# A change to a kernel

A Trainium2 kernel in Tile. Each change is traced through the code before it is run; then its result is given, and at the end why.

## The inputs

From the reference program:

~~~python
D_MODEL = 1024
BATCH = 1
SEQ = 256
DEPTH = 2
CTX_LEN = 256
GRID_W = 64
N_HEADS = 8
QK_NOPE_DIM = 128
QK_ROPE_DIM = 64
V_HEAD_DIM = 128
Q_LORA_RANK = 256
KV_LORA_RANK = 256
ROPE_BASE = 10000.0
Q_BLOCK = 128
MLA_SCALE = (QK_NOPE_DIM + QK_ROPE_DIM) ** -0.5
MLA_WIDTH = N_HEADS * V_HEAD_DIM
S5_WIDTH = 1024
S5_GROUP = 16
S5_GROUPS = S5_WIDTH // S5_GROUP
S5_STATE = 64
DT_MIN = 1e-3
DT_MAX = 1e-1
D_FF = 2816
FFN_RESIDUAL_WEIGHT = 0.5
N_ADA = 9
EPS = 1e-6
IN_SPLITS = (Q_LORA_RANK, KV_LORA_RANK, QK_ROPE_DIM, S5_WIDTH, D_MODEL)
IN_COLS = Q_LORA_RANK + KV_LORA_RANK + QK_ROPE_DIM + S5_WIDTH + 2 * D_MODEL
kernel_name = "hybrid_mla_s5_macaron_dit"
~~~

The reference program's inputs, by name, type and shape:

~~~text
x: float32 [1, 256, 1024]
c: float32 [1, 1024]
ctx: float32 [1, 256, 1024]
c_ctx: float32 [1024]
ada_w: float32 [2, 1024, 9216]
ada_b: float32 [2, 9216]
norm_pre: float32 [2, 3, 1024]
norm_post: float32 [2, 3, 1024]
ffn_w_gate: float32 [2, 2, 1024, 2816]
ffn_w_up: float32 [2, 2, 1024, 2816]
ffn_w_down: float32 [2, 2, 2816, 1024]
w_in: float32 [2, 1024, 3648]
q_norm: float32 [2, 256]
w_uq: float32 [2, 256, 1536]
kv_norm: float32 [2, 256]
w_ukv: float32 [2, 256, 2048]
w_o_mla: float32 [2, 1024, 1024]
s5_a_re: float32 [2, 2, 64, 64]
s5_a_im: float32 [2, 2, 64, 64]
s5_log_dt: float32 [2, 2, 64]
s5_b_re: float32 [2, 2, 64, 64, 16]
s5_b_im: float32 [2, 2, 64, 64, 16]
s5_c_re: float32 [2, 2, 64, 16, 64]
s5_c_im: float32 [2, 2, 64, 16, 64]
s5_d: float32 [2, 1024]
glu_w: float32 [2, 1024, 1024]
glu_b: float32 [2, 1024]
w_o_s5: float32 [2, 1024, 1024]
w_out: float32 [2, 1024, 1024]
~~~

## The kernel

This version passes the check below. Parts that the changes do not touch are left out, as marked.

~~~python
import heapq
from collections import defaultdict, deque
from contextlib import ExitStack, contextmanager
import numpy as np
import concourse.bass as bass
import concourse.tile as tile
from concourse import mybir
F32 = mybir.dt.float32
F32R = mybir.dt.float32r
I32 = mybir.dt.int32
AF = mybir.ActivationFunctionType
ALU = mybir.AluOpType
PSUM = bass.MemoryType.PSUM
DRAM = bass.MemoryType.DRAM
L = 2
D = 1024
TOK = 512
NB = 8
FF_SEGS = (5, 5, 4, 4, 4)
LEAD = 4
# ... lines 21 to 32 stand in the diff
def _ap(t, extra, dims):
    return t.strided(extra, dims)
def _f(t):
    return t.bitcast(F32)
def _ffn_plan():
    segs, b0 = [], 0
    for n in FF_SEGS:
        segs.append(list(range(b0, b0 + n)))
        b0 += n
    plan = [("gu", 0, b) for b in segs[0]]
    for i in range(1, len(segs)):
        lead = segs[i][:1] if i < len(segs) - 1 else segs[i]
        plan += [("gu", i, b) for b in lead]
        plan.append(("dn", i - 1, None))
        plan += [("gu", i, b) for b in segs[i][len(lead):]]
    plan.append(("dn", len(segs) - 1, None))
    return segs, plan
class View:
    def __init__(self, root, arr, dt):
# ... lines 52 to 57 left out
    def rearrange(self, pattern, **sizes):
        left, right = pattern.split("->")
        groups, inner = [], None
        for w in left.replace("(", " ( ").replace(")", " ) ").split():
# ... lines 62 to 66 left out
            elif inner is None:
# ... lines 68 to 71 left out
        for n, st, names in zip(self.arr.shape, self.arr.strides, groups):
            known = 1
            for w in names:
                known *= sizes.get(w, 1)
            for w in reversed(names):
                k = sizes.get(w, n // known)
# ... lines 78 to 84 left out
    def to_broadcast(self, shape):
        return View(self.root, np.broadcast_to(self.arr, shape), self.dt)
    def strided(self, extra, dims):
        arr = np.lib.stride_tricks.as_strided(
            self.root.base.reshape(-1)[self.offset() + extra:], [self.arr.shape[0]] + [n for _, n in dims],
            [self.arr.strides[0]] + [st for st, _ in dims])
# ... lines 91 to 95 left out
    def extent(self):
        p, c = divmod(self.offset(), self.root.cols)
        key = c, self.arr.shape[1:], self.arr.strides[1:]
        if key not in MASKS:
            at = np.array([c])
            for n, st in zip(*key[1:]):
                at = (at[:, None] + st * np.arange(n if st else 1)).reshape(-1)
# ... lines 103 to 116 left out
class Root:
    def __init__(self, cols, dt, tag=None, name=None, held=None):
# ... lines 119 to 122 left out
        self.uses, self.left, self.live, self.until, self.users = [], 0, held is not None, 0, []
        self.groups = []
    def held(self):
        if self.tile is None:
# ... lines 127 to 130 left out
class Scratch:
    def __init__(self, ap, key):
        self.ap, self.key = ap, key
    def __getitem__(self, idx):
        key = self.key
        for i in idx if isinstance(idx, tuple) else (idx,):
            if isinstance(i, int):
                key += (i,)
            elif i.start is not None and i.stop is not None and i.stop - i.start == 512:
# ... lines 140 to 153 left out
class Engine:
    def __init__(self, rec, name, code):
        self.rec, self.name, self.code = rec, name, code
    def __getattr__(self, method):
        return lambda *a, **kw: self.rec.record(self, method, a, kw)
class Recorder:
    CROSS, DMA_IN, DMA_OUT = 150, 650, 1000
    LATENCY = {("PE", "PE"): 0, ("PE", "DVE"): 196, ("PE", "ACT"): 197, ("PE", "POOL"): 224, ("PE", "SP"): 190,
               ("DVE", "DVE"): 127, ("DVE", "PE"): 202, ("ACT", "ACT"): 153, ("ACT", "PE"): 230}
    SPARE = {"slot": 8}
    TABLE, TILE = 1283, 90
    TABLES = {AF.Silu: 1, AF.Sigmoid: 2, AF.Exp: 3, AF.Gelu_apprx_tanh: 4}
    def __init__(self, tc):
        self.tc = tc
        nc = tc.nc
        self.tensor, self.vector = Engine(self, "tensor", "PE"), Engine(self, "vector", "DVE")
# ... lines 170 to 174 left out
    def tag(self, name, pool, cols, bufs):
        self.tags[name] = Tag(name, pool, cols, bufs)
# ... lines 177 to 180 left out
    def lasting(self, tile, shape, dt):
# ... lines 182 to 184 left out
        return View(r, r.base.reshape(shape), dt)
    @contextmanager
    def aside(self, late, pace=0.0, lazy=False):
        old = self.shift, self.side, self.pace, self.lazy
        self.shift, self.side, self.pace, self.lazy = self.shift + late, True, pace, lazy
        yield
# ... lines 191 to 193 left out
    def cost(self, eng, method, a, kw):
        out = a[0]
        n = int(np.prod(out.shape[1:])) if isinstance(out, View) else 0
        if method == "dma_start":
            return 1038 if eng == "POOL" else 525
        if eng == "PE":
            lhs, rhs = (a[1], a[2]) if method == "matmul" else (a[1], a[2])
            passes = 1 if rhs.dt != F32 else 4 if method == "matmul" else 2
            m = max(lhs.shape[-1], 32)
            if m < 128:
                return 28 + max(n, m) * passes * m / 307.2
            return 2.5 + max(n * passes / 2.4, 53.3 * min(passes, 2) * (1 if method == "transpose" else 2))
        if eng == "ACT":
            ptr = sum(isinstance(kw.get(k), View) for k in ("bias", "scale"))
            return 155 + 0.714 * n + 60 * ptr
        if eng == "POOL":
            return 150 + 2.1 * n
        if method in ("tensor_scalar", "memset", "tensor_copy"):
# ... lines 212 to 217 stand in the diff
    def record(self, engine, method, a, kw):
        op = Op()
        op.eng, op.name = engine.code, method
        op.call = engine.name, method, a, kw
        op.dur = self.cost(engine.code, method, a, kw)
        if engine.code == "DVE":
            self.shift += self.pace * op.dur
            self.spent += self.pace * op.dur
        op.key = self.now + self.shift
        op.preds, op.succs, op.roots, op.n = {}, [], [], 0
        op.bytes = 0
        if method == "dma_start":
            v = a[0] if isinstance(a[0], View) else a[1]
            op.bytes = 4 * int(np.prod(v.shape))
            d = a[1] if isinstance(a[0], View) else a[0]
            d = d.ap if isinstance(d, Scratch) else d
            if d.ap[-1][0] != 1 or d.ap[-1][1] < 128:
                op.bytes *= 2
        views = [(v, False) for v in a[1:]] + [(v, k == "accum_out") for k, v in kw.items()] + [(a[0], True)]
# ... lines 237 to 241 left out
        if engine.code == "PE":
            starts = kw.get("start", True)
            before = a[0].root.groups
            for o in before if starts else before[:1]:
                if o is not op:
# ... lines 247 to 249 left out
        if engine.code == "ACT" and method == "activation":
            op.mode = self.TABLES.get(a[2], 0)
        elif engine.code == "PE":
            op.mode = 1 if a[1].shape[-1] <= 32 else 2
        op.lazy = self.lazy
        op.main = engine.code == "PE" and not self.side
# ... lines 256 to 259 left out
    def touch(self, op, v, write):
# ... lines 261 to 263 left out
        for u in root.uses:
            o, w, q0, q1, k = u
            over = q0 < p1 and p0 < q1 and k & m
            if over and (write or w) and o is not op:
# ... lines 268 to 272 left out
        if root.tag is not None and root not in op.roots:
# ... lines 274 to 284 left out
    def schedule(self):
        ops = self.ops
        for i, op in enumerate(ops):
# ... lines 288 to 298 left out
        for op in ops:
            for r in op.roots:
                if r.users[0] is op:
# ... lines 302 to 307 left out
        engines = ["PE", "DVE", "ACT", "POOL", "SP"]
# ... lines 309 to 318 left out
        pull = dict(dict.fromkeys(engines, 0), ACT=TABLE_PULL, PE=TILE_PULL)
        order, t, left = [], 0.0, len(ops)
        self.front = 0.0
        def retry(g, i):
            op = g.parked.pop(i, None)
            if op is not None:
                heapq.heappush(ready[op.eng], (op.key, i, op))
        def wake(g):
            if g.bufs:
                for _, i in heapq.nsmallest(6, ((op.key, i) for i, op in g.parked.items())):
                    retry(g, i)
            retry(g, self.head)
        while left:
            while releases and releases[0][0] <= t:
# ... lines 333 to 339 left out
            for e in engines:
# ... lines 341 to 344 left out
                while w and w[0][0] <= t:
                    _, k, i, op = heapq.heappop(w)
                    heapq.heappush(z if op.lazy else r, (k, i, op))
                while z and z[0][0] <= self.front:
                    heapq.heappush(r, heapq.heappop(z))
                op, aside = None, []
                while r and r[0][0] <= self.front + WINDOW:
                    k, i, o = heapq.heappop(r)
                    if op is not None and k > op.key + pull[e]:
                        aside.append((k, i, o))
                        break
                    if op is not None and o.mode not in (0, mode[e]):
                        aside.append((k, i, o))
                        continue
                    if op is None and o.mode not in (0, mode[e]):
                        lack = self.lacks(o)
                        if lack is None:
                            op = o
                        else:
                            lack.tag.parked[i] = o
                        continue
                    lack = self.lacks(o)
                    if lack is None:
                        if op is not None:
                            aside.append((op.key, op.preds, op))
                        op = o
                        break
# ... lines 372 to 378 stand in the diff
                if op is None:
                    continue
                self.allot(op, retry)
                extra = 0
                if op.mode not in (0, mode[e]):
                    extra = self.TABLE if e == "ACT" else self.TILE if op.mode == 2 else 0
                    mode[e] = op.mode
                moved = True
                left -= 1
                op.start = t
                free[e] = op.end = t + op.dur + extra
                if op.bytes:
                    dma = max(dma, op.end + self.DMA_IN + 1000 * (e == "POOL")) + op.bytes / 360.0
                    op.end = dma
                if op.main:
                    self.front = max(self.front, op.key)
                order.append(op)
                op.done = True
                if op.preds == self.head:
                    while self.head < len(ops) and ops[self.head].done:
# ... lines 399 to 406 left out
                for s in op.succs:
                    lat = self.DMA_OUT if op.bytes else self.LATENCY.get((op.eng, s.eng), self.CROSS)
# ... lines 409 to 427 left out
    def lacks(self, op):
        for r in op.roots:
            if not r.live:
                g = r.tag
                same = sum(not q.live and q.tag is g for q in op.roots)
                if len(g.bufs) < same or r.lo > self.head and (
                        g.held[self.head:r.lo].max() + same > g.size
                        or op.key > self.front + SOON and len(g.bufs) < same + self.SPARE.get(g.name, 0)
                        or op.lazy and op.key > self.front and len(g.bufs) < same + LAZY_SPARE.get(g.name, 0)):
# ... lines 437 to 448 left out
    def emit(self):
        real = lambda v: v.real() if isinstance(v, View) else v.ap if isinstance(v, Scratch) else v
        for op in self.schedule():
            engine, method, a, kw = op.call
            getattr(getattr(self.tc.nc, engine), method)(*[real(v) for v in a], **{k: real(v) for k, v in kw.items()})
class Trunk:
    def __init__(self, tc, ctx, io):
        self.rec = self.nc = Recorder(tc)
        self.io = io
        pool = lambda name, **kw: ctx.enter_context(tc.tile_pool(name=name, bufs=1, **kw))
        self.cp = pool("consts")
        self.xp = pool("resid")
        self.bp = pool("blocks")
        self.pp = pool("psum", space=PSUM)
        self.dp = pool("scratch", space=DRAM)
        self.n = 0
        self.fillers = []
        r = self.rec
        r.tag("slot", self.bp, 512, SLOTS)
        r.tag("half", self.bp, 256, HALVES)
        r.tag("row", self.bp, 128, ROWS)
        r.tag("acc", self.pp, 512, 7)
        r.tag("raw", self.bp, 512, self.RAW)
        r.tag("whi", self.bp, 512, self.SPL)
        r.tag("wlo", self.bp, 512, self.SPL)
        r.tag("adr", self.bp, 128, 2)
        r.tag("tt", self.bp, 1024, 1)
# ... lines 476 to 481 stand in the diff
    def blk(self, n=512, dt=F32, name="b"):
        if name == "rs":
            return self.rec.tile("row", 128, dt, name)[:, 0:n]
        if n <= 256 and name in TEMPS:
            return self.rec.tile("half", 256, dt, name)[:, 0:n]
        return self.rec.tile("slot", 512, dt, name)[:, 0:n]
    sblk = blk
    def sm(self, n, dt=F32, tag="sm"):
        return self.rec.tile(tag, n, dt, tag)
    def acc(self):
        return self.rec.tile("acc", 512, F32, "acc")
    aux = acc
    def add_filler(self, gen, interval, delay=0.0, late=0, pace=0.0, lazy=False):
        self.fillers.append([self.rec.now + delay, interval, gen, late, pace, lazy])
    def tick(self):
        for f in list(self.fillers):
            while f[0] <= self.rec.now:
                self.rec.spent = 0.0
                with self.rec.aside(f[0] - self.rec.now + f[3], *f[4:]):
                    d = next(f[2], 0)
# ... lines 502 to 504 left out
                f[0] += (f[1] if d is None else d) + self.rec.spent
    def drain(self, gen=None):
        for f in list(self.fillers):
            if gen is None or f[2] is gen:
                with self.rec.aside(0):
                    for _ in f[2]:
# ... lines 511 to 513 left out
    def set_stream(self, items):
        self.chunks = [(src[:, c:min(c + 512, n)], min(512, n - c), side)
                       for src, n, side in items for c in range(0, n, 512)]
        self.count = [-(-n // 512) for _, n, _ in items]
# ... lines 518 to 540 left out
    def gemm(self, out, w, rhs, u0=0):
        for k, r in enumerate(rhs):
            self.mm3(out, w, u0 + k, r, k == 0, k == len(rhs) - 1)
    def split(self, src, n=512, hi=None, lo=None, scale=None):
        hi = self.blk(n, F32R, "hi") if hi is None else hi
        lo = self.blk(n, F32R, "lo") if lo is None else lo
# ... lines 547 to 561 left out
    def rsqrt(self, v):
        nc = self.nc
        n = v.shape[-1]
        y, w, z = (self.blk(n, name="rs") for _ in range(3))
# ... lines 566 to 575 left out
    def rstd(self, r, width, n=1):
        v = self.blk(64 * n, name="rs")
        self.nc.vector.tensor_scalar(v, self.region(r, n), 1.0 / width, EPS, op0=ALU.mult, op1=ALU.add)
        return self.rsqrt(v)
    def spread(self, p, y):
        p = self.aux()[:, 0:256] if p is None else p
        for j in range(4):
            self.nc.tensor.matmul(p[:, 64 * j:64 * j + 64], self.ident[:, 32 * j:32 * j + 1].to_broadcast([128, 128]),
                                  y, start=True, stop=True)
        return p
    def squares(self, src):
        q = self.blk(256, name="sq")
        self.nc.scalar.activation(self.flat(q) if len(src.shape) == 3 else q, src, AF.Square)
        return q
    def close(self, l, s, i, h, po, fast, last=False):
# ... lines 591 to 596 left out
        xy = self.blk(256, name="sq")
        e = self.nc.vector if fast else self.nc.gpsimd
        e.tensor_tensor(self.flat(xy), self.part(self.x[i][:], h), po, op=ALU.mult)
        self.stat(3 * h + 1, G2[:, c:c + 1].to_broadcast([128, 32]), q)
        self.stat(3 * h + 2, G[:, c:c + 1].to_broadcast([128, 32]), xy)
    ADA_AHEAD = 4
    def ada_gen(self, units):
        nc = self.nc
        halves = [(l, m, h) for l, m in units for h in range(2)]
        halves[1:3] = halves[2], halves[1]
        pieces = [(*x, kt) for x in halves for kt in range(8)]
        tiles = {}
        nxt = 0
        def load(upto):
            nonlocal nxt
            while nxt < min(upto, len(pieces)):
                l, m, h, kt = pieces[nxt]
                w = self.rec.tile("slot", 512, F32, "aw")
                c = m * 1024 + h * 512
                nc.sync.dma_start(w, self.io["ada_w"][l, kt * 128:(kt + 1) * 128, c:c + 512])
                tiles[nxt] = w
                nxt += 1
        tail = []
        def finish(l, m, h, row):
            tp = self.aux()[:, 0:128]
            nc.tensor.transpose(tp, row, self.ident)
            c = m * 8 + h * 4
            nc.vector.tensor_tensor(_ap(self.mods[l], c * 2, [[2, 4], [1, 2]]), _ap(tp, 0, [[32, 4], [1, 2]]),
                                    _ap(self.adab, l * 72 + c, [[1, 4], [0, 2]]), op=ALU.add)
            if h == 1:
                self.have[l, m] = True
        for i, (l, m, h, kt) in enumerate(pieces):
            load(i + 1)
            if kt == 2 and tail:
                finish(*tail.pop())
            c = 0
            w = tiles.pop(i)
            for j in range(4):
                nc.tensor.matmul(self.misc[32 * j:32 * j + 32, c:c + 128], self.silu[:, kt, :],
                                 w[:, j * 128:(j + 1) * 128], start=False, stop=False, skip_group_check=True)
            if kt == 7:
                row = self.sm(128, tag="adr")
                nc.scalar.activation(row, self.misc[:, c:c + 128], AF.Copy)
                nc.scalar.activation(self.misc[:, c:c + 128], self.zeros, AF.Copy)
                tail.append((l, m, h, row))
# ... lines 642 to 653 stand in the diff
        o = A.rearrange("p (b r) -> p b r", r=2)
        for b in (slice(0, 4), slice(4, 8)):
            nc.vector.tensor_scalar(o[:, b], v[:, b], 1.0, None, op0=ALU.add)
            nc.vector.tensor_tensor(o[:, b], o[:, b], g[:, b], op=ALU.mult)
# ... lines 658 to 665 stand in the diff
        o = G.rearrange("p (b r) -> p b r", r=2)
        nc.vector.tensor_tensor(o, v, g, op=ALU.mult)
        if weight != 1.0:
            nc.vector.tensor_scalar(G, G, weight, None, op0=ALU.mult)
        G2 = self.const([128, 16], name="cG2")
        nc.vector.tensor_tensor(G2, G, G, op=ALU.mult)
        self.gcoef[l, s] = G, G2
    def lead(self, nrm, evac):
        for h in (1,) if nrm.xonly else (0, 1):
            for j in range(LEAD // 2):
                ws = [self.wget(), self.wget()]
                bank = self.acc()
                for k in range(NB):
                    if j == 0:
                        with self.rec.ahead(URGENT):
                            nrm.block(h, k)
                    rhs = tuple(self.part(t, h) for t in nrm.h[k])
                    for i in range(2):
# ... lines 684 to 686 left out
    def fill_ada(self, n):
        for _ in range(n):
            if next(self.ada, 0) == 0:
                return
    def gated(self, sg, pg, pu, out):
        nc = self.nc
        nc.scalar.activation(sg, pg, AF.Silu)
# ... lines 694 to 696 left out
    def ffn(self, l, f, xonly, nrm, nxt):
# ... lines 698 to 704 left out
        def evac(h, j, bank):
            if j not in g:
                g[j] = self.blk(n, F32R, "hi"), self.blk(n, F32R, "lo")
            sg = self.flat(self.blk(256, name="sg"))
# ... lines 709 to 711 left out
        for kind, si, b in plan[LEAD // 2:]:
            if kind == "gu":
# ... lines 714 to 717 left out
                g[b] = self.blk(n, F32R, "hi"), self.blk(n, F32R, "lo")
                self.gated(self.blk(n, name="sg"), pg, pu_, g[b])
# ... lines 720 to 725 left out
            for ob in range(NB):
# ... lines 727 to 732 left out
                if si == 0:
                    y[ob] = self.blk(n, name="y")
# ... lines 735 to 740 left out
        for h in ((1,) if xonly else (0, 1)):
            u = 0
            for ob in range(NB):
# ... lines 744 to 752 left out
                self.close(l, s, ob, h, yv, ob > 5, out.pre is None)
# ... lines 754 to 757 left out
    def mixer(self, l, last, nrm, nxt):
# ... lines 759 to 770 left out
        self.add_filler(s5, 2200.0)
# ... lines 772 to 776 left out
        def evac(hf, j, bank):
            for i in range(2):
                b = 2 * j + i
                if hf == 0:
                    ut[b] = self.blk(name="u")
# ... lines 782 to 788 left out
        for b in range(LEAD, NB):
# ... lines 790 to 792 left out
            ut[b] = self.blk(name="u")
# ... lines 794 to 796 left out
        def lora(rhs, nn, gcol, r0):
            raw = []
            for b in range(2):
# ... lines 800 to 802 left out
                r = self.blk(nn, name="lr")
# ... lines 804 to 826 left out
        kr = self.blk(name="kr")
# ... lines 828 to 833 left out
        for j in range(2):
            for b in range(NB):
# ... lines 836 to 838 left out
                sg = self.blk(n, name="sg")
# ... lines 840 to 843 left out
        def reload(j, b):
            t = self.blk(n, name="sgr")
# ... lines 846 to 850 left out
        def load_y(b):
            yv, uv = self.blk(n, name="ys"), self.blk(n, name="ur")
# ... lines 853 to 883 left out
        for b in range(NB):
# ... lines 885 to 887 left out
            sg = self.blk(n, name="sg")
            nc.scalar.activation(sg, p[:, 0:n], AF.Sigmoid, bias=self.gb[:, l * 8 + b:l * 8 + b + 1], scale=1.0)
# ... lines 890 to 907 left out
        y = [self.blk(n, name="y") for _ in range(NB)]
# ... lines 909 to 934 left out
    def rope(self, t):
# ... lines 936 to 938 left out
        r = self.blk(256, name="rp")
# ... lines 940 to 942 left out
    def attention(self, l, xo, cq, ckv, krh, krl):
# ... lines 944 to 947 left out
        def project_q(g):
# ... lines 949 to 956 left out
            r = self.blk(n, name="qr")
            nc.scalar.activation(r, p, AF.Copy)
            self.rope(r[:, x0:x0 + 256])
            st = [self.blk(n, F32R, "qs") for _ in range(2)]
# ... lines 961 to 997 left out
        def softmax(p, nk):
            mx, ss = self.sm(1, tag="mx"), self.sm(1, tag="ss")
            nc.vector.tensor_reduce(mx, p, axis=mybir.AxisListType.X, op=ALU.max)
            nc.vector.tensor_scalar(mx, mx, -SCALE, None, op0=ALU.mult)
            e = self.blk(nk, name="pr")
            nc.scalar.activation(e, p, AF.Exp, bias=mx, scale=SCALE, accum_out=ss)
# ... lines 1004 to 1007 left out
        def scores(qs, kv, j):
            out = {}
            for half in parts:
                nk = 512 if half else 256
                for t in range(2):
                    p = self.acc()[:, 0:nk]
                    c0 = (x0 if half else 0) + t * 128
                    score(p, qs, kv, j, slice(c0, c0 + 128), nk)
                    out[half, t] = softmax(p, nk)
            return out
        def apply(hd, kv, j, pr):
            vv = kv[1]
            oh_, ol_ = self.blk(n, F32R, "ohi"), self.blk(n, F32R, "olo")
            o[hd] = (oh_, ol_)
            for half in parts:
                npair = 2 if half else 1
                pt = []
                for kp in range(npair):
                    p = self.acc()
                    for i in range(2):
                        for t in range(2):
                            c = (kp * 2 + i) * 128
                            nc.tensor.transpose(p[:, i * 256 + t * 128:i * 256 + (t + 1) * 128],
                                                pr[half, t][:, c:c + 128], self.ident)
# ... lines 1032 to 1044 left out
                else:
                    oh, ol = self.part(oh_, half), self.part(ol_, half)
# ... lines 1047 to 1071 left out
    def s5_tables(self, l):
        nc = self.nc
        v = nc.vector
        W = 192
        prm, prm2 = self.sblk(2 * W, name="prm"), self.sblk(W, name="prm")
        nc.sync.dma_start(prm, self.io["s5p"][l, :, 0:2 * W])
        nc.sync.dma_start(prm2, self.io["s5p"][l, :, 2 * W:3 * W])
        are, aim, ldt = prm[:, 0:W], prm[:, W:2 * W], prm2
        tt = [self.sblk(512, name="ta") for _ in range(8)]
        T = [t[:, i * W:(i + 1) * W] for t in tt for i in range(2)][:15]
        x, th, kf, r, q, tw, em, ex, u, u2, s, c, sh, omc, sn = T
# ... lines 1083 to 1085 left out
        yield
# ... lines 1087 to 1099 left out
        yield
# ... lines 1101 to 1114 left out
        yield
# ... lines 1116 to 1120 left out
        cs, nr, ni, f1, f2, inv = kf, r, q, u, u2, s
        v.tensor_scalar(cs, omc, -1.0, 1.0, op0=ALU.mult, op1=ALU.add)
        v.tensor_tensor(nr, em, cs, op=ALU.mult)
# ... lines 1124 to 1129 left out
        yield
# ... lines 1131 to 1139 left out
        v.tensor_tensor(abr, ex, cs, op=ALU.mult)
        abi = ni
        yield
# ... lines 1143 to 1148 left out
        pc, ps = [cs[:, A]], [sn[:, A]]
        for i in range(8):
            w = self.sm(64, tag="phw")
# ... lines 1152 to 1156 left out
        yield
        def ladder(cols):
# ... lines 1159 to 1163 left out
            for m, (a, b) in zip((1, 2, 4), cols):
                bb = [t.unsqueeze(2).to_broadcast([128, 64, m]) for t in (a, b)]
# ... lines 1166 to 1170 left out
        yield
        E["hi"] = ladder([(pc[6 + i], ps[6 + i]) for i in range(3)])
        yield
        X = {}
        tmp = [self.sblk(512, name="xt") for _ in range(2)]
        V = lambda t: t.rearrange("p (c j) -> p c j", j=8)
        def powers(re, im, cr, ci, i0):
# ... lines 1178 to 1183 left out
            for m in (1, 2, 4):
                k = min(m, 8 - i0 - m)
                bb = [t[:, :, i0 + m - 1:i0 + m].to_broadcast([128, 64, k]) for t in (Rv, Iv)]
# ... lines 1187 to 1189 left out
        for d in range(2):
# ... lines 1191 to 1196 left out
            yield
        re, im = self.sblk(512, name="fr"), self.sblk(512, name="fi")
        powers(re, im, abr[:, A], abi[:, A], 1)
        yield
        fo = (self.sblk(512, name="fo"), self.sblk(512, name="fo"))
        fb = [t[:, A].unsqueeze(2).to_broadcast([128, 64, 8]) for t in (f1, f2)]
# ... lines 1203 to 1208 left out
        yield
    def s5_build(self, l):
        nc = self.nc
        v = nc.vector.tensor_tensor
        if self.s5t is None:
            yield from self.s5_tables(l)
# ... lines 1215 to 1229 left out
        def load(b):
            t = [self.sblk(k, name="pa") for k in (512, 512, 256)]
            for i, k in enumerate((512, 512, 256)):
                nc.sync.dma_start(t[i], self.io["s5b"][l, b, :, i * 512:i * 512 + k])
# ... lines 1234 to 1236 left out
        for b in range(NB):
            ec, es, w1, w2 = (self.sblk(512, name="e") for _ in range(4))
            hi = [_ap(t, 64 * b, [[8, 8], [1, 8], [0, 8]]) for t in E["hi"]]
            lo = [_ap(t, 64 * b, [[8, 8], [0, 8], [1, 8]]) for t in E["lo"]]
            for o, (x1, y1, x2, y2), op, w in ((ec, (hi[0], lo[0], hi[1], lo[1]), ALU.subtract, w1),
# ... lines 1242 to 1246 left out
                yield
            for i, t in enumerate((ec, es)):
                later(1, lambda i=i, t=t, b=b: nc.gpsimd.dma_start(
                    self.stg[l][b][:, 4096 + 512 * i:4608 + 512 * i], t))
        for b in range(NB):
# ... lines 1252 to 1255 left out
            for d in range(2):
                gs = [t[:, d * 64 + 8 * b:d * 64 + 8 * b + 8].unsqueeze(2).to_broadcast([128, 8, 16]) for t in (g1, g2)]
# ... lines 1258 to 1267 left out
            yield
# ... lines 1269 to 1271 left out
            def kernels(PT, half, stg=stg, kp=kp, c0=c0):
                for j in (2 * half, 2 * half + 1):
                    def mm(col, n, ops):
                        for i, (d, gi, rhs) in enumerate(ops):
# ... lines 1276 to 1282 left out
                for d in range(2):
                    o = 2048 + d * 1024 + half * 512
# ... lines 1285 to 1289 left out
            for half in range(2):
                PT = {}
                for d in range(2):
                    P, W = self.sblk(512, name="P"), self.sblk(512, name="PW")
                    g0 = 8 * b + 4 * half
                    cs = [_ap(t, d * 128 + 64 * half, [[16, 4], [0, 8], [1, 16]]) for t in (pa[:, 256:512], pc)]
# ... lines 1296 to 1300 left out
                    v(pv, xs[0], cs[0], op=ALU.mult)
                    v(wv, xs[1], cs[1], op=ALU.mult)
                    v(P, P, W, op=ALU.add)
                    PT[d] = P
                    if d == 1:
                        later(3, lambda PT=PT, half=half, f=kernels: f(PT, half))
                    step()
                    yield
            later(5, kout)
            V = lambda t: t.rearrange("p (a s c) -> p a s c", a=4, s=8)
            for d in range(2):
# ... lines 1312 to 1316 left out
                for ri, (x1, y1, x2, y2, op) in enumerate(((fr, br, fi, bi, ALU.subtract), (fr, bi, fi, br, ALU.add))):
# ... lines 1318 to 1330 left out
                    yield
        while queue:
            step()
            yield
    def s5_run(self, l, xo):
# ... lines 1336 to 1342 left out
        def load_m(b):
            t = [self.sblk(512, name="m1l") for _ in range(6)]
# ... lines 1345 to 1348 left out
        def load_p(b):
            t = [self.sblk(512, name="pl") for _ in range(4)]
# ... lines 1351 to 1362 left out
        def readout_x(b, X, uc, pf, tt):
            py = self.aux()
            for gi in range(8):
                a, g2 = gi // 2, gi % 2
                half, gg = gi // 4, gi % 4
                q = slice(32 * gg, 32 * gg + 32)
                ops = ((pf[half], gg * 128, X[g2][:, a * 128 + k0:a * 128 + 64]),
                       (pf[2 + half], gg * 128, X[g2][:, a * 128 + 64:a * 128 + 96]),
                       (tt, gi * 128, uc[:, gi * 64 + k0:gi * 64 + 64]))
                for i, (w, c, xs) in enumerate(ops):
                    nc.tensor.matmul(py[q, half * 128:half * 128 + 128], xs, w[:, c:c + 128], start=(i == 0),
                                     stop=(i == 2))
            yt = self.blk(256, name="yt")
# ... lines 1376 to 1379 left out
        def readout(b, X, uc, pf, tt):
# ... lines 1381 to 1383 left out
            for gi in range(8):
                a, g2 = gi // 2, gi % 2
                half, gg = gi // 4, gi % 4
                ops = ((pf[half], gg * 128, X[g2][:, a * 128 + k0:a * 128 + 64]),
                       (pf[2 + half], gg * 128, rev(X[g2], a * 128 + 64)),
                       (tt, gi * 128, uc[:, gi * 64 + k0:gi * 64 + 64]))
                for i, (w, c, rhs) in enumerate(ops):
# ... lines 1391 to 1400 left out
        while self.u_ready < 1:
            yield
        u_next = load_u(0)
        yield 14000.0
        prev = None
        for b in range(NB + 1):
            if prev is not None:
                store(prev[0], readout(*prev))
                prev = None
                yield
# ... lines 1411 to 1415 left out
            pss = [self.acc() for _ in range(2)]
# ... lines 1417 to 1427 left out
            yield
            pv = [ps.rearrange("p (c r j) -> p c r j", r=2, j=64) for ps in pss]
            def rotate(o, e, ri):
                for i, ps in enumerate(pv):
                    v(V(o)[:, 4 * i:4 * i + 4], V(e)[:, 4 * i:4 * i + 4], ps[:, :, ri, :], op=ALU.mult)
            t1, t2, t3, t4 = (self.sblk(512, name="t") for _ in range(4))
# ... lines 1434 to 1436 left out
            yield
# ... lines 1438 to 1444 left out
            yield
            nc.vector.memset(V(R)[:, :, 0:1], 0.0)
            w1, w2 = (self.sblk(512, name="w") for _ in range(2))
            nc.vector.tensor_tensor_scan(w1, R, t1, 0.0, op0=ALU.mult, op1=ALU.add)
            nc.vector.tensor_tensor_scan(w2, R, t3, 0.0, op0=ALU.mult, op1=ALU.add)
            yield
            if b + 1 < NB:
                while self.u_ready <= b + 1:
                    yield
                u_next = load_u(b + 1)
            X = [self.sblk(512, name="X") for _ in range(2)]
# ... lines 1456 to 1459 left out
            for o, x1, x2 in ((t1, w1, ec), (t2, w2, es), (t3, w1, es), (t4, w2, ec)):
                v(V(o)[:, :, at], V(x1)[:, :, at], V(x2)[:, :, at], op=ALU.mult)
                if o is t3:
                    yield
            pair = lambda t: t.rearrange("p (a d j) -> p a d j", d=2, j=64)
            for ri, (a_, b_, op) in enumerate(((t1, t2, ALU.subtract), (t3, t4, ALU.add))):
# ... lines 1466 to 1473 left out
                if ri == 0:
                    yield
            yield
            yield
            prev = (b, X, uc, pf, tt)
    def stream(self):
        io = self.io
        items = []
        add = lambda src, n, side=False: items.append((src, n, side))
        for l in range(L):
            def ffn(f):
                gu, dn = io["w_gu"], io["w_dn"]
                segs, plan = _ffn_plan()
                halves = 1 if l == L - 1 and f == 1 else 2
# ... lines 1488 to 1501 left out
            for h in range(2):
                for b in range(LEAD):
                    add(io["w_in"][l, b], 1024, h == 1)
            for b in range(LEAD, 29):
                add(io["w_in"][l, b], 1024)
            for g in range(4):
                add(io["w_q"][l, g], 768)
                add(io["w_kv"][l, g], 1024)
            for m in range(4):
                for b in range(8):
                    add(io["w_sq"][l, m, b], 1024)
            for b in range(4, 8) if l < L - 1 else ():
                add(io["w_sq"][l, 3, b], 1024, True)
            ffn(1)
        return items
    def run(self):
        nc, io = self.nc, self.io
        ld = lambda shape, src, name: self._ld(shape, src, name)
        cvec = ld([128, 8, 2], io["cvec"], "cvec")
        self.silu = self.const([128, 8, 32])
        nc.vector.memset(self.silu, 0.0)
        nc.scalar.activation(self.silu[:, :, 0:2], cvec, AF.Silu)
        self.misc = self.rec.lasting(self.pp.tile([128, 512], F32, name="misc", tag="misc", bufs=1), [128, 512], F32)
        nc.vector.memset(self.misc, 0.0)
        self.ones = self.const([128, 32])
        nc.vector.memset(self.ones, 1.0)
        self.zeros = self.const([128, 128])
# ... lines 1529 to 1538 stand in the diff
        nc.gpsimd.dma_start(self.adab, io["ada_b"])
        self.fill_ada(1)
        self.npre = ld([128, 48], io["npre"], "npre")
        self.x = [self.rec.lasting(self.xp.tile([128, 512], F32, name=f"x{i}"), [128, 512], F32) for i in range(NB)]
        self.sgn = ld([128, 1], io["sgn"], "sgn")
        dr = lambda shape, nm: [Scratch(self.dp.tile(shape, F32, name=f"{nm}{l}")[:], (nm, l)) for l in range(L)]
        self.u_dram = dr([NB, 8, 128, 64], "ud")
        self.y_dram = dr([NB, 8, 128, 64], "yd")
        self.sig_dram = dr([2, NB, 128, 512], "sd")
        self.k_dram = dr([NB, 128, 240], "kd")
        self.stg = dr([NB, 128, 5120], "stg")
        self.set_stream(self.stream())
        nc.vector.memset(self.s5c["bz"], 0.0)
        bld = self.s5_build(0)
        for i in range(NB):
            nc.sync.dma_start(self.x[i], io["x"][i])
            self.fill_ada(1)
        nrm = Norm(self, None, (0, 0), None, False)
        for i in range(NB):
            for h in range(2):
                self.stat(3 * h, self.ones, self.squares(self.part(self.x[i][:], h)))
        for h in range(2):
            nc.vector.tensor_scalar(self.ve[h], self.region(3 * h), D * EPS, None, op0=ALU.add)
            nc.vector.memset(self.region(3 * h), 0.0)
            nrm.chain(h)
        self.fill_ada(8)
        self.make_coef(0, 0)
        self.rot = ld([128, 128], io["rot"], "rot")
        self.cos = ld([128, 256], io["cos"], "cos")
        self.sin = ld([128, 256], io["sin"], "sin")
        self.npost = ld([128, 48], io["npost"], "npost")
        self.qn = ld([128, 4], io["qn"], "qn")
        self.kvn = ld([128, 4], io["kvn"], "kvn")
# ... lines 1572 to 1577 stand in the diff
                self.add_filler(bld, 0.0, 1000.0, LATE_B, PACE_A)
            def to_mixer(y):
                self.drain(bld)
                self.s5t = None
                self.make_coef(l, 1)
                return Norm(self, (l, 0), (l, 1), y, False)
            def to_ffn2(y):
                self.make_coef(l, 2)
                return Norm(self, (l, 1), (l, 2), y, xo)
            def to_next(y):
                if xo:
                    return Norm(self, (l, 2), None, y, True, io["out"])
                self.make_coef(l + 1, 0)
                return Norm(self, (l, 2), (l + 1, 0), y, False)
            nrm = self.ffn(l, 0, False, nrm, to_mixer)
            nrm = self.mixer(l, xo, nrm, to_ffn2)
            if not xo:
                bld = self.s5_build(l + 1)
                self.add_filler(bld, 0.0, 1000.0, LATE_C, PACE_B)
# ... lines 1597 to 1599 left out
    def _ld(self, shape, src, name):
        t = self.const(shape, name=name)
        self.nc.sync.dma_start(t, src)
        return t
class Norm:
    def __init__(self, T, post, pre, y, xonly, out=None):
        self.T, self.post, self.pre, self.y, self.xonly, self.out = T, post, pre, y, xonly, out
        self.h = [None] * NB
        self.bc = {}
    def chain(self, h):
        T, v = self.T, self.T.nc.vector
        bank = T.acc()
        b1, b2 = bank[:, 0:256], bank[:, 256:512]
        self.bc[h] = T.flat(b1), T.flat(b2)
        if self.post is not None:
            r = T.rstd(3 * h, D)
            T.spread(b1, r)
            if self.pre is not None:
                a = T.blk(64, name="rs")
                v.tensor_tensor(a, r, T.region(3 * h + 1), op=ALU.mult)
                v.scalar_tensor_tensor(a, T.region(3 * h + 2), 2.0, a, op0=ALU.mult, op1=ALU.add)
                v.tensor_tensor(a, a, r, op=ALU.mult)
                v.tensor_tensor(T.ve[h], T.ve[h], a, op=ALU.add)
            v.memset(T.region(3 * h, 3), 0.0)
        if self.pre is not None:
            w = T.blk(64, name="rs")
            v.tensor_scalar(w, T.ve[h], D * EPS, 1.0 / D, op0=ALU.max, op1=ALU.mult)
            T.spread(b2, T.rsqrt(w))
    def block(self, h, i):
        T, nc = self.T, self.T.nc
        b1, b2 = self.bc[h]
        xv = T.part(T.x[i][:], h)
        c = i * 2 + h
        if self.post is not None:
            G = T.gcoef[self.post][0]
            t = T.flat(T.blk(256, name="po"))
            nc.vector.scalar_tensor_tensor(t, T.part(self.y[i], h), G[:, c:c + 1], b1, op0=ALU.mult, op1=ALU.mult)
            (nc.vector if i < 2 else nc.gpsimd).tensor_tensor(xv, xv, t, op=ALU.add)
        if self.out is not None:
            nc.sync.dma_start(self.out[i].rearrange("p (s k) -> p s k", s=8), xv)
        if self.pre is None:
            return
        A, B = T.coef[self.pre]
        if self.h[i] is None:
            n = 256 if self.xonly else 512
            self.h[i] = T.blk(n, F32R, "hhi"), T.blk(n, F32R, "hlo")
        hi, lo = (T.part(t, h) for t in self.h[i])
        t, w = (T.flat(T.blk(256, name="pn")) for _ in range(2))
        nc.vector.tensor_tensor(t, xv, b2, op=ALU.mult)
        nc.scalar.activation(hi, t, AF.Identity, bias=B[:, c:c + 1], scale=A[:, c:c + 1])
        nc.scalar.activation(w, t, AF.Identity, bias=B[:, c:c + 1], scale=A[:, c:c + 1])
        nc.vector.tensor_tensor(lo, w, _f(hi), op=ALU.subtract)
def build(tc, io):
    with ExitStack() as ctx:
        t = Trunk(tc, ctx, io)
# ... lines 1655 to 1657 left out
def _cols(v):
    v = np.asarray(v)
    return np.ascontiguousarray(np.moveaxis(v.reshape(-1, 128), 0, 1))
def _tok(a):
    return np.asarray(a).reshape(32, 8, 8, 128).transpose(2, 3, 1, 0)
def _chan(a, axis):
    a = np.asarray(a)
    s = a.shape
    a = a.reshape(s[:axis] + (8, 8, 16) + s[axis + 1:])
    return np.swapaxes(a, axis + 1, axis + 2).reshape(s)
def _blocks(w):
    k, m = w.shape
    return np.asarray(w).reshape(k // 128, 128, m // 128, 128).transpose(2, 1, 0, 3).reshape(m // 128, 128, k)
def layout(i):
    a = {k: np.asarray(v) for k, v in i.items()}
    o = {}
    c = np.ascontiguousarray
    xs = np.stack([_tok(a["ctx"][0]), _tok(a["x"][0])], axis=3)
# ... lines 1676 to 1681 stand in the diff
    o["w_gu"] = gu.reshape(L, 2, 2, 8, 128, 22, 128).transpose(0, 1, 5, 2, 4, 3, 6).reshape(L, 2, 22, 2, 128, 1024)
    dn = a["ffn_w_down"].reshape(L, 2, 22, 128, 8, 128)
    parts, k0 = [], 0
    for seg in FF_SEGS:
        p = dn[:, :, k0:k0 + seg].transpose(0, 1, 4, 2, 3, 5).reshape(L, 2, seg, 8, 128, 128)
        parts.append(p.transpose(0, 1, 2, 4, 3, 5).reshape(L, 2, seg, 128, 1024))
        k0 += seg
    o["w_dn"] = np.concatenate(parts, axis=2)
    wi, wq, wkv, sq = [], [], [], []
    for l in range(L):
        w = a["w_in"][l]
        cq, ckv, kr, u, gm, gs = np.split(w, np.cumsum([256, 256, 64, 1024, 1024]).tolist(), axis=1)
        wi.append(_blocks(np.concatenate([_chan(u, 1), cq, ckv, kr, kr, gm, gs], axis=1)))
        q = a["w_uq"][l].reshape(2, 128, 4, 2, 192)
        nope = q[..., 0:128].transpose(2, 1, 3, 0, 4).reshape(4, 128, 512)
        rope = q[..., 128:192].transpose(2, 1, 0, 3, 4).reshape(4, 128, 256)
        wq.append(np.concatenate([nope, rope], axis=2))
        kv = a["w_ukv"][l].reshape(2, 128, 4, 2, 256)
        kn = kv[..., 0:128].transpose(2, 1, 3, 0, 4).reshape(4, 128, 512)
        vv = kv[..., 128:256].transpose(2, 1, 0, 3, 4).reshape(4, 128, 512)
        wkv.append(np.concatenate([kn, vv], axis=2))
        sq.append(np.stack([_blocks(a["w_o_mla"][l]), _blocks(_chan(_chan(a["glu_w"][l], 0), 1)),
                            _blocks(_chan(a["w_o_s5"][l], 0)), _blocks(a["w_out"][l])]))
    o["w_in"], o["w_q"], o["w_kv"], o["w_sq"] = (np.stack(t) for t in (wi, wq, wkv, sq))
# ... lines 1706 to 1708 left out
    p = np.stack([a["s5_a_re"], a["s5_a_im"], ldt], axis=1)
    pa = p.reshape(L, 3, 2, 32, 2, 64).transpose(0, 4, 5, 1, 3, 2).reshape(L, 128, 3, 64)
    pb = p.transpose(0, 4, 1, 2, 3).reshape(L, 64, 3, 128)
    o["s5p"] = np.concatenate([pa, np.concatenate([pb, pb], axis=1)], axis=3).reshape(L, 128, 576)
    b = np.stack([a["s5_b_re"], a["s5_b_im"]], axis=1)
    cc = np.stack([a["s5_c_re"], a["s5_c_im"]], axis=1)
    ba = b.reshape(L, 2, 2, 8, 4, 2, 64, 16).transpose(0, 3, 5, 6, 1, 2, 4, 7).reshape(L, 8, 128, 256)
    bs = b.reshape(L, 2, 2, 8, 8, 64, 16).transpose(0, 3, 1, 5, 2, 4, 6)
    cs = cc.reshape(L, 2, 2, 8, 8, 16, 64).transpose(0, 3, 1, 6, 2, 4, 5)
    st = lambda t: (t.reshape(L, 8, 128, 256), t[:, :, ::-1].reshape(L, 8, 128, 256))
    b1, b2 = st(bs)
    c1, c2 = st(cs)
# ... lines 1721 to 1730 left out
    tok = (8 * np.arange(32)[None, :] + np.arange(8)[:, None]).reshape(-1)
    inv = np.float32(10000.0) ** (-np.arange(16, dtype=np.float32) / np.float32(16))
    ar = (tok // 64).astype(np.float32)[None, :] * inv[:, None]
    ac = (tok % 64).astype(np.float32)[None, :] * inv[:, None]
    ang = np.concatenate([ar, ar, ac, ac] * 2, axis=0)
# ... lines 1736 to 1738 left out
def kernel(**inputs):
# ... lines 1740 to 1742 left out
    arrays, io = {}, {}
    for k, v in layout(inputs).items():
        arrays[f"in_{k}_dram"] = v
        io[k] = nc.dram_tensor(f"in_{k}_dram", v.shape, mybir.dt.from_np(v.dtype), kind="ExternalInput").ap()
    io["out"] = nc.dram_tensor("out_0_dram", (8, 128, 256), F32, kind="ExternalOutput").ap()
    with tile.TileContext(nc) as tc:
        build(tc, io)
    r = run_bass_kernel_spmd(nc, [arrays], core_ids=[0])
    y = np.asarray(r.results[0]["out_0_dram"]).reshape(8, 128, 8, 32)
    return np.ascontiguousarray(y.transpose(3, 2, 0, 1).reshape(1, 256, 1024))
~~~

## The check

Each version is built for the chip and then run in the instruction-level simulator with its race detector on. The run must end, and the outputs must be finite and agree with the reference within bounds. A version can fail by a data race, a semaphore race, a deadlock, NaN or inf, wrong values, a read of memory that it has not written, or a refusal by the build. The simulator fills memory that was never written with NaN and refuses most reads of bytes that still belong to an earlier tile. Tile gives a tile its slot at its first write; tiles of one tag take their slots in the order in which the code first writes them, while other ready work may be reordered; a deadlock over slots is found when the kernel is built.

## Change 1, to the kernel above

~~~diff
--- before.py
+++ after.py
@@ -21,12 +21,14 @@
 LATE_A, LATE_B, LATE_C, URGENT = 0, 10000, 10000, 1500
 PACE_A, PACE_B = 1.4, 2.8
 WINDOW, SOON, TABLE_PULL, TILE_PULL = 20000, 3000, 4000, 8000
-SLOTS, HALVES, ROWS = 65, 12, 10
+SLOTS, HALVES, ROWS = 61, 12, 10
 W_AHEAD = 10000
 TEMPS = ("sq", "bc", "pn", "po", "rs", "sg", "rp", "adr", "yt")
 SCALE = float((128 + 64) ** -0.5)
 EPS = 1e-6
 MAGIC = 12582912.0
+ADA_ROWS = [(0, 5), (0, 6), (0, 7), (0, 8), (1, 0), (1, 1), (1, 2), (1, 3), (1, 4), (1, 5), (1, 6), (1, 7), (1, 8)]
+ROWS_FROM, ROWS_PACE = 300000.0, 4.0
 ADA_PACE = 7500.0
 LAZY_GAP, LAZY_DMA = 150, 2000
 LAZY_SPARE = {"slot": 6}
@@ -212,6 +214,8 @@
             return 67 + 0.52 * n
         if method == "tensor_reduce":
             return 67 + 1.04 * int(np.prod(a[1].shape[1:]))
+        if method == "tensor_tensor_reduce":
+            return 200 + 1.042 * n
         if method == "reciprocal":
             return 70 + 6.2 * n
         return 67 + 1.042 * n + (62 if method == "scalar_tensor_tensor" and isinstance(a[2], View) else 0)
@@ -372,7 +376,7 @@
                     lack.tag.parked[i] = o
                 for x in aside:
                     heapq.heappush(r, x)
-                if op is None and z and not (e == "PE" and w and w[0][0] < t + LAZY_GAP
+                if op is None and z and not (e in ("PE", "DVE") and w and w[0][0] < t + LAZY_GAP
                                              or z[0][2].bytes and dma > t + LAZY_DMA):
                     if self.lacks(z[0][2]) is None:
                         op = heapq.heappop(z)[2]
@@ -476,6 +480,7 @@
         r.tag("phw", self.bp, 64, 2)
         for t in ("mx", "ss"):
             r.tag(t, self.bp, 1, 6)
+        r.tag("ah", self.bp, 1, 4)
     def const(self, shape, dt=F32, name="c"):
         self.n += 1
         return self.rec.lasting(self.cp.tile(shape, dt, name=f"{name}{self.n}"), shape, dt)
@@ -642,12 +647,41 @@
             yield
         finish(*tail.pop())
         yield
+    def ada_rows(self, units):
+        nc = self.nc
+        cs = {}
+        for r in (1, 0):
+            cs[r] = [self.const([128, 512], name="crow") for _ in range(2)]
+            for i in range(2):
+                nc.sync.dma_start(cs[r][i], self.io["crow"][r, i].to_broadcast([128, 512]))
+                nc.scalar.activation(cs[r][i], cs[r][i], AF.Silu)
+        for u, (l, m) in enumerate(units):
+            both = l < L - 1 or m < 5
+            for b in range(8):
+                w = [self.blk(name="ar") for _ in range(2)]
+                for i in range(2):
+                    nc.sync.dma_start(w[i], self.io["ada_t"][u, b, :, i * 512:i * 512 + 512])
+                for r in (0, 1) if both else (1,):
+                    c = m * 16 + b * 2 + r
+                    to = self.mods[l][:, c:c + 1]
+                    half = self.sm(1, tag="ah")
+                    for i in range(2):
+                        o = self.blk(name="aj") if r == 0 else w[i]
+                        nc.vector.tensor_tensor_reduce(
+                            o, w[i], cs[r][i], op0=ALU.mult, op1=ALU.add, scale=1.0,
+                            scalar=half if i else self.adab[:, l * 72 + m * 8 + b:l * 72 + m * 8 + b + 1],
+                            accum_out=to if i else half)
+                yield
+            self.have[l, m] = True
+    def need(self, l, m):
+        while not self.have.get((l, m)):
+            next(self.adv if (l, m) in ADA_ROWS else self.ada)
     def modv(self, l, m):
         return self.mods[l][:, m * 16:(m + 1) * 16]
     def make_coef(self, l, s):
         nc = self.nc
-        while not all(self.have.get((l, m)) for m in (3 * s, 3 * s + 1)):
-            next(self.ada)
+        for m in (3 * s, 3 * s + 1):
+            self.need(l, m)
         A = self.const([128, 16], name="cA")
         g = self.npre[:, (l * 3 + s) * 8:(l * 3 + s) * 8 + 8].unsqueeze(2).to_broadcast([128, 8, 2])
         v = self.modv(l, 3 * s + 1).rearrange("p (b r) -> p b r", r=2)
@@ -658,8 +692,7 @@
         self.coef[l, s] = (A, self.modv(l, 3 * s))
     def make_gcoef(self, l, s, weight):
         nc = self.nc
-        while not self.have.get((l, 3 * s + 2)):
-            next(self.ada)
+        self.need(l, 3 * s + 2)
         G = self.const([128, 16], name="cG")
         g = self.npost[:, (l * 3 + s) * 8:(l * 3 + s) * 8 + 8].unsqueeze(2).to_broadcast([128, 8, 2])
         v = self.modv(l, 3 * s + 2).rearrange("p (b r) -> p b r", r=2)
@@ -1529,10 +1562,12 @@
         nc.vector.memset(self.zeros, 0.0)
         self.ve = [self.const([128, 64], name="ve") for _ in range(2)]
         self.mods = [self.const([128, 144]) for _ in range(L)]
+        nc.vector.memset(self.mods[L - 1], 0.0)
         self.have, self.coef, self.gcoef = {}, {}, {}
         self.s5t = self.gate = None
         self.s5c = dict(r8=self.const([128, 64]), g1=self.const([128, 128]), g2=self.const([128, 128]), bz=self.const([128, 512]))
-        self.ada = self.ada_gen([(l, m) for l in range(L) for m in range(9)])
+        self.ada = self.ada_gen([(l, m) for l in range(L) for m in range(9) if (l, m) not in ADA_ROWS])
+        self.adv = self.ada_rows(ADA_ROWS)
         self.adab = self.const([128, 144], name="adab")
         self.ident = self.const([128, 128], name="ident")
         nc.gpsimd.dma_start(self.ident, io["ident"])
@@ -1572,6 +1607,7 @@
         self.sd = ld([128, 16], io["sd"], "sd")
         self.gb = ld([128, 16], io["gb"], "gb")
         self.add_filler(self.ada, ADA_PACE, 2000.0, LATE_A, 0.0, True)
+        self.add_filler(self.adv, 0.0, ROWS_FROM, LATE_A, ROWS_PACE, True)
         for l in range(L):
             xo = l == L - 1
             if l == 0:
@@ -1676,6 +1712,8 @@
     o["x"] = xs.reshape(8, 128, 512)
     o["cvec"] = np.stack([a["c_ctx"].reshape(8, 128), a["c"][0].reshape(8, 128)], axis=-1).transpose(1, 0, 2)
     o["ada_w"] = a["ada_w"]
+    o["ada_t"] = np.stack([a["ada_w"][l][:, m * 1024:m * 1024 + 1024].T.reshape(8, 128, 1024) for l, m in ADA_ROWS])
+    o["crow"] = np.stack([a["c_ctx"].reshape(2, 1, 512), a["c"][0].reshape(2, 1, 512)])
     o["ada_b"] = _cols(a["ada_b"])
     o["npre"], o["npost"] = _cols(a["norm_pre"]), _cols(a["norm_post"])
     gu = np.stack([a["ffn_w_gate"], a["ffn_w_up"]], axis=2)
~~~

### Trace

1. The hunks, in order.
- `SLOTS` goes from 65 to 61: tag "slot", tiles of [128, 512] fp32, 2 KiB per partition each. New constants `ADA_ROWS` (13 units), `ROWS_FROM`, `ROWS_PACE`.
- `cost` gains an entry for `tensor_tensor_reduce`.
- `schedule`: the hold on lazy ops now covers DVE as well as PE.
- New tag "ah": 1 column, 4 buffers.
- New `ada_rows` and `need`. They touch `cs` (four const tiles), "slot" tiles "ar" and "aj", "ah", `adab`, `mods`, and DRAM `crow` and `ada_t`.
- `make_coef` and `make_gcoef` call `need`.
- `run`: memset of `mods[1]`, `ada` cut to five units, `adv` created and added as a lazy filler.
- `layout`: `ada_t` [13, 8, 128, 1024] and `crow` [2, 2, 1, 512].

2. Space. Removed: 4 × 2048 = 8192 bytes per partition. Added: 4 × 2048 = 8192 bytes of "crow" consts, plus four one-column "ah" buffers with padding. Growth is a few hundred bytes at most. The total cannot be formed, since `RAW` and `SPL` are left out.

3. Does `ada_gen` survive the shorter list? Units are (0,0) to (0,4), so 10 halves and 80 pieces. `halves[1:3] = halves[2], halves[1]` gives (0,0,0), (0,1,0), (0,0,1), (0,1,1), as before. The start-up calls take 1 + 8 + 8 = 17 steps, well under 80. `have[0,4]` is set by the final `finish(*tail.pop())`, which a `yield` follows, so `next(self.ada)` returns. `fill_ada` uses `next(self.ada, 0)` and returns on exhaustion. In `adv`, `self.have[l, m] = True` comes after the yield of b = 7; for (1,8) no yield follows, so a `next(self.adv)` inside `need` would raise StopIteration there. Followed in step 8.

4. Indices. The old writer `finish` uses offset `c * 2` with `c = m * 8 + h * 4` and dims [[2,4],[1,2]]: column m·16 + (4h + j)·2 + r, bias column l·72 + m·8 + block. The new writer uses `c = m * 16 + b * 2 + r` and bias `l * 72 + m * 8 + b`. First trip (0,5), b = 0: columns 80 and 81, bias 40. Middle (1,0), b = 3: columns 6 and 7, bias 75. Last (1,8), b = 7, r = 1: column 143, bias 143; both tiles have 144 columns. `cvec` stacks `c_ctx` at r = 0 and `c` at r = 1, and `crow` stacks them the same way. `ada_t[u, b]` has output channel b·128 + p on partition p and the 1024 inputs along the row; i picks inputs 0..511 or 512..1023, matching `crow[r, i]`. The layouts agree.

5. Arithmetic. For i = 0 the scalar is the bias and the sum goes to `half`; for i = 1 the scalar is `half` and the sum goes to `to`. If `scalar` seeds the reduction, the result is bias + Σ w·silu(c) over 1024 inputs. The Trainium skill does not say what `tensor_tensor_reduce` does with `scalar`, so this stays an open risk. For r = 0 the product goes to a fresh "aj" tile; r = 1 runs second and overwrites `w[i]` in place, with output and input the same view. The r = 0 read of `w[i]` is recorded first, and `touch` tests `over and (write or w)`, so the overwrite follows it.

6. Operands. All are SBUF fp32 starting at partition 0, on DVE: two tensor inputs, one [128,1] pointer scalar or seed, one accumulator output. No PSUM operand, no start in differing quadrants. Neighbours on DVE: i = 1 reads `half` right after i = 0 wrote it. The Trainium skill, "VectorE: DVE Perf Modes", warns that a [P,1] value read by the next DVE op is stale without a semaphore. Here `accum_out` counts as a write in `views` (`k == "accum_out"`), and the ops are emitted under Tile, which places the semaphore from the tile's access history. The "aj" tiles are written and never read; each has one user and frees after it.

7. The broadcast load. `self.io["crow"][r, i]` is a DRAM pattern [1, 512], widened to [128, 512] with step 0. The Trainium skill, "DMA: Bandwidth & Descriptors", allows a source to repeat; the destination names each element once, the dtype is unchanged, and 128 partitions lead. `record` reads `d.ap[-1]`, which is [1, 512]. The call is `to_broadcast` on a real access pattern, not on `View`; its definition is not printed. The Silu runs in place on ACT after the DMA, a plain read-after-write on one tile.

8. The end of `adv`. The generator has 104 yields; call 105 sets `have[1,8]` and ends. Through `tick`, `next(f[2], 0)` absorbs the end. Through `need(1, 8)`, StopIteration would escape and stop the build. So the filler has to finish before `make_gcoef(1, 2, ...)`. Each step advances `f[0]` by `spent` = 4.0 × DVE time; one op costs 200 + 1.042·512 ≈ 733 ns. Units with `both`: four of layer 0 and (1,0) to (1,4), nine units × 8 × 4 ops = 288. Units (1,5) to (1,8): 4 × 8 × 2 = 64. Total 352 × 733 × 4 ≈ 1.03 ms, ending near `now` = 1.33 ms; steps pulled by `need` run outside `tick` and bring that earlier. Against this: one FFN over 512 tokens is 528 weight tiles × 3 matmuls (`mm3`) × 216 ns ≈ 340 µs. Three such FFNs give 1.03 ms; each mixer has about 29 × 8 × 3 × 216 ns ≈ 150 µs for `w_in` alone (less in layer 1, where some of it runs over 256 columns), plus 32 `w_sq` blocks of like size and attention. The last FFN therefore starts near 1.6 ms, after 1.33 ms. How `now` advances and where `make_gcoef` is called are left out. Unit (1,7) is safe: call 97 sets its flag and yields.

9. Unwritten columns. For l = 1, m ≥ 5 only odd columns are written, yet `make_gcoef` reads all 16 of `modv`. `nc.vector.memset(self.mods[L - 1], 0.0)` writes them first, so they read 0. They serve h = 0 only: m = 5 gates the last mixer's post-norm and m = 6 to 8 the last FFN, where `Norm(..., xo)` and `for h in (1,) if nrm.xonly` keep to h = 1. Context still needed for keys uses (1,0) to (1,4), which have both rows. `mods[0]` columns 80 to 143 are fully written with both r. `adab` is loaded before `adv` first runs.

10. Slot pressure. A step holds two "ar" tiles and at most two short-lived "aj" tiles, with 61 slots. `lacks` refuses an allocation when `g.held[...].max() + same > g.size`, and the emitted order is the scheduled one. Whether the program-order peak fits 61 cannot be counted from the printed lines. The hold on lazy DVE ops only delays them while a waiting op is within 150 ns.

11. Weighing. No fault is certain. Possible ones, by order met: StopIteration at `need(1, 8)`, against which the pacing leaves margin; a slot or space shortfall at 61; the meaning of `scalar`. The riskiest new access is the read of the even columns of `mods[1]` for m ≥ 5, closed by `nc.vector.memset(self.mods[L - 1], 0.0)`. The version is expected to pass.

Verdict before the run: it passes the check (chance of passing: 66 in 100).

### Result

The version passed the check.

## Why change 1 passed

A near version read memory that it had not written, or went out of bounds:

~~~text
RuntimeError: Attempt to read data for sbuf tensor c8_77 (id: 13) accessed memory that's partially uninitialized
~~~

From that version to this one:

~~~diff
--- before.py
+++ after.py
@@ -1563,4 +1563,5 @@
         self.ve = [self.const([128, 64], name="ve") for _ in range(2)]
         self.mods = [self.const([128, 144]) for _ in range(L)]
+        nc.vector.memset(self.mods[L - 1], 0.0)
         self.have, self.coef, self.gcoef = {}, {}, {}
         self.s5t = self.gate = None
~~~

The weakest place is `self.mods[L - 1]`. In `ada_rows`, `both = l < L - 1 or m < 5` is false for units (1,5) to (1,8), so the loop runs `(1,)` only and writes `c = m * 16 + b * 2 + 1`. The even columns 80 to 142, 32 of them, get no sum. The readers take the whole range: `modv` returns `[:, m * 16:(m + 1) * 16]`, read by `make_gcoef` for m = 5 and 8 and by `make_coef` for m = 7.

`nc.vector.memset(self.mods[L - 1], 0.0)` writes those columns first. The near version lacks only that line and stops with "accessed memory that's partially uninitialized" on `c8_77`. The message names no instruction; the tile is `mods[1]`, since the printed lines make it the eighth `const` (name `c8`) and the one line that differs writes that tile alone; the reader is likely `make_gcoef(1, 1, ...)`, the first to need such a unit. The message shows it for this read: every byte that the instruction reads must have been written, used later or not. In the earlier kernel `finish` wrote both columns of each pair through `[[2, 4], [1, 2]]`.

The zeros feed only h = 0, which the `xonly` norms skip, so stale values there would likely not reach the output on a chip; not run.

The trace in hindsight. Step 9 decided it, naming the memset that the near version lacks. One detail, in step 8: "plus 32 `w_sq` blocks" for each mixer counts blocks, not stream items; `stream` adds 4 more items when `l < L - 1`, blocks 4 to 7 of the last matrix a second time, so 36 items in layer 0 and 32 in layer 1. The margin is not reduced by it. Step 8 rested on left-out lines for how `now` advances and where `make_gcoef` is called; steps 2 and 10 could not form their totals; steps 5 and 7 rested on unprinted definitions. The pass settles, for the build and the simulator, that no StopIteration escapes, 61 slots suffice, and `scalar` gives values within bounds. It settles nothing about the chip.

To carry over. When a new writer skips columns that the old writer filled, list every reader of the tile and compare its whole access range with what is still written; where the reader is a VectorE instruction, as here, columns whose results go unused still need a write before the read.
